# A change to a kernel

A Trainium2 kernel in raw Bass. Each change is traced through the code before it is run; then its result is given, and at the end why.

## The inputs

From the reference program:

~~~python
D_MODEL = 2048
BATCH = 1
SEQ = 512
DEPTH = 1
MIX_W = D_MODEL
ATT_W = MIX_W // 2
HEAD_DIM = 128
N_ATT_HEADS = ATT_W // HEAD_DIM
CONV_W = MIX_W // 4
CONV_TAPS = 3
POOL_W = MIX_W - ATT_W - CONV_W
POOL_WINDOWS = (2, 4, 8, 16)
POOL_GROUP = POOL_W // len(POOL_WINDOWS)
Q_BLOCK = 128
LN_EPS = 1e-5
DEEPNORM_ALPHA = (2 * DEPTH) ** 0.25
DEEPNORM_BETA = (8 * DEPTH) ** -0.25
IN_WIDTHS = (ATT_W, ATT_W, ATT_W, ATT_W, N_ATT_HEADS,
             CONV_W, CONV_W, CONV_W, CONV_W, POOL_W, POOL_W)
IN_W = sum(IN_WIDTHS)
IN_SPLITS = tuple(sum(IN_WIDTHS[:i + 1]) for i in range(len(IN_WIDTHS) - 1))
CHUNK = 64
D_MIX = D_MODEL
ATTN_WIDTH = D_MIX // 2
SSD_WIDTH = D_MIX - ATTN_WIDTH
ATTN_HEAD_DIM = 128
ATTN_Q_HEADS = ATTN_WIDTH // ATTN_HEAD_DIM
ATTN_KV_HEADS = 2
ROPE_THETA = 500000.0
ROPE_PARTIAL_DIV = 4
IDX_HEADS = 16
IDX_HEAD_DIM = 64
IDX_TOPK_MAX = 256
SSD_HEAD_DIM = 64
SSD_HEADS = SSD_WIDTH // SSD_HEAD_DIM
SSD_GROUPS = 4
SSD_STATE = 128
SSD_CONV = 4
def setup_inputs(seed=0):
    out = dict(first_inputs(seed))
    for name, value in second_inputs(seed + 1).items():
        if name != "x":
            out[name + "_2"] = value
    return out
def setup_inputs(seed=0):
    import zlib
    import numpy as np
    out = dict(_drawn_inputs(seed))
    spreads = {}
    factors = {'pool_scale': 4.027, 'conv_b_2': 8.0, 'd_skip_2': 2.692, 'ln_b_2': 5.569}
    for name, (base, spread) in spreads.items():
        noise = np.random.default_rng([zlib.crc32(name.encode()), seed]).standard_normal(out[name].shape)
        drawn = base * np.exp(spread * noise) if base else spread * noise
        out[name] = __import__('jax').numpy.asarray(drawn.astype(out[name].dtype))
    for name, factor in factors.items():
        out[name] = (out[name] * factor).astype(out[name].dtype)
    return out
~~~

## The kernel

This version passes the check below. Parts that the changes do not touch are left out, as marked.

~~~python
from contextlib import ExitStack, contextmanager
import concourse.bass as bass
from concourse import mybir
import numpy as np
P = 128
S = 512
D = 2048
QB = S // P
KT = D // P
UNIT = 1024
UK = UNIT // P
HEADS = 8
SSD_HEADS = 16
# ... lines 14 to 23 left out
T_CONV = T_HEAD1 + 4 * HEADS
T_POOL = T_CONV + 4 * 4
T_BACK1 = T_POOL + 2 * 4
T_MISC = T_BACK1 + 28
T_SSD = T_MISC + 1
T_IDX = T_SSD + 6 * GROUPS
T_KV = T_IDX + 8
T_HEAD2 = T_KV + 4
T_BACK2 = T_HEAD2 + 2 * HEADS
T_END = T_BACK2 + 16
ROUNDS = T_END // 2
HALF = D // 2
NORM_CUTS = [(0, 1024, D)] * (QB - 1) + [(0, 1024, 1536, D)]
STORED = [16 * QB, 16 * QB + 16 * (2 * QB + 1)]
# ... lines 38 to 43 stand in the diff
SPLIT = range(1, 40, 2)
STREAMED = {"A11": 0, "A12": 8, "S4": 16}
MADE_UNITS = {"A22": 0, "S2": 8, "S3": 16, "S1": 24}
MADE = 32
BLOCKS_OF = {"S3": ["C21", "C22"], "A22": ["C21"], "S2": ["C21", "C22", "C12"], "A11": ["C21", "C22", "C11", "C12"],
             "S1": ["C22", "C12"], "A12": ["C11"], "S4": ["C12"]}
FIRST_OF = {"C21": "S3", "C22": "S3", "C12": "S2", "C11": "A11"}
LAST_OF = {"C21": "A11", "C22": "S1", "C11": "A12", "C12": "S4"}
SUMMED = ["S3 0:4", "S3 4:8", "S2 0:4", "S2 4:7", "S2 7:8", "S1 0:4", "S1 4:8", "S4 0:4", "S4 4:8"]
CUT = ["S3 0:4", "S3 4:8", "S2 0:4", "S2 4:7", "S2 7:8", "S1 0:4", "S1 4:8", "S4 0:4", "S4 4:8"]
LEFT, RIGHT = slice(S // 2, S), slice(0, S // 2)
X_CUTS = [(0, 1), (1, 2)] + [(k, k + 2) for k in range(2, KT, 2)]
PC = {}
# ... lines 57 to 63 left out
        self.eng, self.sem, self.n, self.off = eng, sem, 0, 0
# ... lines 65 to 84 left out
def block_kernel(nc, x_t, x_rows, w_fg, stream, params, pool_w, ln1, ln2, rope_idx, rope_qk, out):
# ... lines 86 to 90 left out
    sums_dram = nc.dram_tensor("sums_dram", [MADE, P, UNIT], fp32, kind="Internal").ap()
    cum_dram = nc.dram_tensor("cum_dram", [HEADS, S], fp32, kind="Internal").ap()
    with ExitStack() as ctx:
        def sb(name, shape, dt=fp32):
            return ctx.enter_context(nc.sbuf_tensor(name, shape, dt))
        def sem(name):
            return ctx.enter_context(nc.semaphore(name))
# ... lines 98 to 102 left out
        raw = sb("raw", [P, 4, UNIT])
        w_hi = sb("w_hi", [P, 4, UNIT], fp32r)
        w_lo = sb("w_lo", [P, 4, UNIT], fp32r)
# ... lines 106 to 119 left out
        bias = sb("bias", [P, QB, S])
        probs = sb("probs", [P, QB, S])
        probsT_at = nc.sbuf_base
        probsT_at = nc.sbuf_base
        probsT = sb("probsT", [P, QB, S])
        wide_at = nc.sbuf_base
        wide = sb("wide", [P, D])
# ... lines 127 to 145 left out
        stats = sb("stats", [P, QB, 4, 6])
        mv = sb("mv", [P, QB, 2])
        rstd = sb("rstd", [P, QB, 2])
        top8 = sb("top8", [P, QB, 8])
        ea = sb("ea", [SSD_HEADS, 1])
        table_of = sb("table_of", [P, 1])
        late_hi = [nc.alloc_sbuf_tensor_at("late_hi0", [P, UNIT], fp32r, offset=kT_at),
                   nc.alloc_sbuf_tensor_at("late_hi1", [P, UNIT], fp32r, offset=vN_at)]
        late_lo = [nc.alloc_sbuf_tensor_at(f"late_lo{i}", [P, UNIT], fp32r, offset=raw_at + (2 + i) * 4 * UNIT) for i in range(2)]
        sum_hi = [nc.alloc_sbuf_tensor_at(f"sum_hi{i}", [P, UK, S // 2], fp32r, offset=a) for i, a in enumerate((kT_at, wide_at))]
# ... lines 156 to 166 stand in the diff
        k_hi = nc.alloc_sbuf_tensor_at("k_hi", [P, S], fp32r, offset=spare + 2 * 4 * S)
        k_lo = nc.alloc_sbuf_tensor_at("k_lo", [P, S], fp32r, offset=spare + 3 * 4 * S)
        pT_lo = nc.alloc_sbuf_tensor_at("pT_lo", [P, 3, S], fp32r, offset=spare + 4 * 4 * S)
        v_lo = nc.alloc_sbuf_tensor_at("v_lo", [P, 3, P], fp32r, offset=spare + 7 * 4 * S)
        v_hi = nc.alloc_sbuf_tensor_at("v_hi", [P, 3, P], fp32r, offset=kT_at + 4 * S)
        pT_hi = nc.alloc_sbuf_tensor_at("pT_hi", [P, 3, S], fp32r, offset=probsT_at)
        pT2_lo = [nc.alloc_sbuf_tensor_at(f"pT2_lo{j}", [P, S - P * j], fp32r, offset=wide_at + 4 * a)
                  for j, a in enumerate((0, S, 2 * S - P))]
        v2_lo = [nc.alloc_sbuf_tensor_at(f"v2_lo{g}", [P, 3, P], fp32r, offset=wide_at + 4 * (9 + 3 * g) * P) for g in range(2)]
        v2_hi = [nc.alloc_sbuf_tensor_at(f"v2_hi{g}", [P, 3, P], fp32r, offset=vN_at + 4 * S * g) for g in range(2)]
# ... lines 177 to 186 left out
        gamma = probsT[:, :, :].rearrange("p a b -> p (a b)")
        beta = wide[:, :]
        gamma1 = [kT[:, 0, :], kT[:, 1, :], rope_q[:, 0, :], rope_q[:, 1, :]]
        beta1 = [vN[:, 0, :, :].rearrange("p j n -> p (j n)"), vN[:, 1, :, :].rearrange("p j n -> p (j n)"), qT, vT]
        xdt = wide[:, 0:1024].rearrange("p (c f) -> p c f", c=QB)
        states = wide[:, 1024:2048].rearrange("p (c f) -> p c f", c=QB)
        resid = [bias, probs]
        fg_raw = vN[:, 0, 0, :].rearrange("p (k c) -> p k c", k=KT)
        def sum_src(part):
            name, k0, k1 = part[:2], int(part[3]), int(part[5])
            if name == "S1":
                return feats[:, k0:k1, RIGHT]
            if name == "S4":
# ... lines 200 to 203 left out
        def end_value(v):
            t = T_BACK2 + 14
            return 4 * (t // 2) + 2 * (t % 2) - 3 + LAST_ORDER.index(v)
        def row(r):
            return feats[:, 4 * r:4 * r + 4, :].rearrange("p a b -> p (a b)")
        def half_row(r, i):
            return row(r)[:, HALF * i:HALF * i + HALF]
        def norm_part(r, i):
            return row(r)[:, NORM_CUTS[r][i]:NORM_CUTS[r][i + 1]]
        rope_i = feats[:, 6:8, :]
        k_idx = vN[:, 1, :, :].rearrange("p j n -> p (j n)")
        blank = probs[:, 3, 0:P]
        XBC = [probs, feats]
        Z = [[probsT[:, 0, :], probsT[:, 1, :]], [feats[:, 4, :], feats[:, 5, :]]]
        LB = [rope_q[:, 0, :], rope_q[:, 1, :], vN[:, 0, :, :].rearrange("p j n -> p (j n)"), gate[:, :]]
        EB = [probsT[:, 3, :], qT[:, :], kT[:, 0, :], kT[:, 1, :]]
        SQ = [tmp[:, :], probsT[:, 2, :]]
        QI = [probs[:, 0, :], probs[:, 1, :], probs[:, 2, :], probs[:, 3, :], probsT[:, 0, :], probsT[:, 1, :],
              feats[:, 0, :], feats[:, 1, :]]
        RELU = [[vT, qT, gate], [bias[:, 0, :], vN[:, 0, :, :].rearrange("p j n -> p (j n)"), probsT[:, 3, :]]]
# ... lines 224 to 227 left out
        HALF_SETS = [B[0:2], B[2:4], [ACC[1], ACC[0]], [O, M]]
        SET_OF = [0, 1, 2, 3, 0, 1, 2, 3, 0, 1, 2, 3, 2, 3]
# ... lines 230 to 245 left out
        consts, waits_passed = sem("consts"), sem("waits_passed")
        plane_hi, planes_ready = sem("plane_hi"), sem("planes_ready")
        act_steps, dve_steps, pool_steps = sem("act_steps"), sem("dve_steps"), sem("pool_steps")
        fg_turn = sem("fg_turn")
        cum_ready, cum_turned = sem("cum_ready"), sem("cum_turned")
        cum_stored, cum_loaded = sem("cum_stored"), sem("cum_loaded")
        scores_done, logits_ready = sem("scores_done"), sem("logits_ready")
        probs_ready, probs_scaled = sem("probs_ready"), sem("probs_scaled")
        probs_turned, probsT_ready, pv_done = sem("probs_turned"), sem("probsT_ready"), sem("pv_done")
        feat_done = sem("feat_done")
# ... lines 256 to 262 stand in the diff
        resid_loaded = [sem("resid_loaded0"), sem("resid_loaded1")]
        ln_loaded, rows_taken = sem("ln_loaded"), sem("rows_taken")
        var_ready, root_ready, rstd_ready = sem("var_ready"), sem("root_ready"), sem("rstd_ready")
        rows_scaled = sem("rows_scaled")
        rest_normed, rows_summed = sem("rest_normed"), sem("rows_summed")
        rows_turned, rows_stored = sem("rows_turned"), sem("rows_stored")
        rest_scaled, act_scaled, bank_scaled = sem("rest_scaled"), sem("act_scaled"), sem("bank_scaled")
        ln1_loaded = [sem(f"ln1_loaded{db}") for db in range(4)]
        decay_kept, decay_loaded = sem("decay_kept"), [[sem(f"decay_loaded{of}{r}") for r in range(4)] for of in range(2)]
# ... lines 272 to 290 left out
        def _(sp):
            def load(m, s, made=0):
                sp.dma_start(raw[:, s, :], stream[at(4 * m + s - 2 - made), :, :].rearrange("u p n -> p (u n)"))\
                    .then_inc(raw_loaded[s], 16)
            def load_x(c):
                k0, k1 = X_CUTS[c]
                sp.dma_start(feats[:, k0:k1, :], x_t[:, k0:k1, :]).then_inc(x_loaded[c], 16)
            sp.dma_start(raw[:, 2, 0:S], stream[0:1, :, 0:S].rearrange("u p n -> p (u n)")).then_inc(half_loaded, 16)
            load_x(1)
            load_x(2)
            sp.dma_start(raw[:, 2, S:UNIT], stream[0:1, :, S:UNIT].rearrange("u p n -> p (u n)")).then_inc(raw_loaded[2], 16)
# ... lines 302 to 304 left out
            for c in range(5, len(X_CUTS)):
                load_x(c)
            load(1, 0)
            load(1, 1)
            sp.wait_ge(planes_ready, UK + 4)
            load(1, 2)
            load(1, 3)
            def load_next(m, s, made=0):
                sp.wait_ge(lo_ready, 4 * m + s - 7)
# ... lines 314 to 327 stand in the diff
                if n - 4 in SPLIT:
                    sp.wait_ge(split_ready, SPLIT.index(n - 4) + 1)
# ... lines 330 to 337 stand in the diff
                    k = first_pair + STREAMED[of] + 4 * pair + n % 4
                    src = stream[k:k + 1, :, :]
                else:
                    k = MADE_UNITS[of] + 4 * pair + n % 4
                    src = sums_dram[k:k + 1, :, :]
                sp.dma_start(raw[:, s, :], src.rearrange("u p n -> p (u n)")).then_inc(raw_loaded[s], 16)
            def load_decay(g, of, bufs):
                for r in range(4):
                    row = SSD_HEADS * of + 4 * g + r
                    sp.dma_start(bufs[r], decay_dram[row:row + 1, :].to_broadcast([P, S])).then_inc(decay_loaded[of][r], 16)
            m0, p0 = tile_at(T_SSD, 6)
            m_misc = tile_at(T_MISC, 0)[0]
            pair_tile = T_CONV + 7
            with sp.Fori(2, pair_tile // 2) as m:
# ... lines 352 to 360 stand in the diff
                load_next(m_misc, s, MADE)
            with sp.Fori(m_misc + 1, m0 + 2) as m:
                for s in range(4):
                    load_next(m, s, MADE)
            for g in range(GROUPS):
                for u in range(12):
                    if u == 2 * p0:
                        if g:
                            sp.wait_ge(ssd_mm, MM_STEPS * (g - 1) + 9)
                        else:
                            sp.wait_ge(decay_kept, 32)
# ... lines 372 to 375 left out
            with sp.Fori(m0 + 2 + 3 * GROUPS, ROUNDS) as m:
                for s in range(4):
                    load_next(m, s, MADE)
            sp.wait_ge(rows_stored, STORED[1])
        @block.gpsimd
        def _(pool):
# ... lines 382 to 395 left out
            def low_part(m, s, count=1):
                pool.wait_ge(hi_ready, 4 * m + s - 3)
                nc.gpsimd.tensor_sub(w_lo[:, s, :], raw[:, s, :], w_hi[:, s, :].bitcast(fp32)).then_inc(lo_ready, count)
# ... lines 399 to 419 left out
            low_parts(1, T_BACK1 // 2)
            low_part(T_BACK1 // 2, 0)
            low_part(T_BACK1 // 2, 1)
            for n in range(UNITS):
                tile = T_BACK1 + n // 2
# ... lines 425 to 437 left out
        def _(pe):
            def mm(o, a, b, start=True, stop=True, onto=False):
                return nc.tensor.matmul(o, a, b, start=start, stop=stop, skip_group_check=onto)
            def turn(o, a):
                k = a.shape[0]
                return nc.tensor.transpose(o, a, ident[0:k, 0:k])
            def project_first():
                parts = {0: 1, 4: 2, UK: 3}
                for e in range(KT):
                    u, k = divmod(e, UK)
# ... lines 448 to 455 left out
                    pe.wait_ge(planes_ready, e + 1)
# ... lines 457 to 466 left out
            def project(tile, acc_before, planes_cut=None, after={}):
# ... lines 468 to 470 left out
                for u in range(2):
                    s = 2 * p + u
                    pe.wait_ge(lo_ready, 4 * m + s - 3)
                    for k in range(UK):
                        e = u * UK + k
                        if planes_cut is not None:
                            pe.wait_ge(planes_ready, planes_cut(e))
# ... lines 478 to 485 left out
            def project_half(tile, half, acc_before=None, after_unit={}):
# ... lines 487 to 490 left out
                for u in range(2):
# ... lines 492 to 494 left out
                    for k in range(UK):
                        e = u * UK + k
                        if e % 4 == 0:
                            pe.wait_ge(planes_ready, 32 + 4 * (2 * half + 1) + e // 4 + 1)
# ... lines 499 to 506 left out
            def head_turn(a):
                for i in range(QB):
                    pe.wait_ge(probs_scaled, 4 * a + i + 1)
                    for j in range(i + 1):
                        last = turn(B[j][:, P * i:P * i + P], probs[:, i, P * j:P * j + P])
                last.then_inc(probs_turned, 1)
            def head_pv(a, g, dst=O):
# ... lines 514 to 518 left out
                mm(dst[:, S - P:S], vN[:, g, QB - 1, :], probsT[:, QB - 1, S - P:S], False, True).then_inc(pv_done, 1)
# ... lines 520 to 538 left out
            def attn_pv1(a):
                pe.wait_ge(v_ready, a + 1)
                if a:
                    pe.wait_ge(feat_done, a)
# ... lines 543 to 546 left out
                mm(O[:, S - P:S], vN[:, 0, QB - 1, :], probsT[:, QB - 1, S - P:S], False, True).then_inc(pv_done, 1)
# ... lines 548 to 573 left out
            project(tile_at(T_CONV, 0), T_CONV - 1)
            project(tile_at(T_CONV, 1), T_CONV)
            head_turn(a)
            project(tile_at(T_CONV, 2), T_CONV + 1)
            attn_pv1(a)
            project(tile_at(T_CONV, 3), T_CONV + 2)
            with pe.Fori(1, 4) as j:
                for t in range(4):
                    project(tile_at(T_CONV, t, j, 4), T_CONV + 4 * j + t - 1)
# ... lines 583 to 600 left out
            def left_side(of, e, i):
                if of[0] == "S":
                    return [sum_of(of, lo)[:, e, P * i:P * i + P] for lo in (False, True)]
                e += UK if of in ("A12", "A22") else 0
                rows = slice(P * i, P * i + P) if of == "A22" else slice(2 * P + P * i, 2 * P + P * i + P)
                return planes_hi[:, e, rows], planes_lo[:, e, rows]
            def unit_products(h, n, i):
                of, u, dst = HALVES[h][0], n % 4, HALF_SETS[SET_OF[h]][i][:, :]
                s = 2 * tile_at(T_BACK1, n // 2)[1] + n % 2
                for k in range(2):
                    hi, lo = w_hi[:, s, S * k:S * k + S], w_lo[:, s, S * k:S * k + S]
                    a_hi, a_lo = left_side(of, 2 * u + k, i)
# ... lines 613 to 616 left out
            def wait_unit(n):
                m, p = tile_at(T_BACK1, n // 2)
                if n in SPLIT:
                    pe.wait_ge(split_ready, SPLIT.index(n) + 1)
                else:
                    pe.wait_ge(lo_ready, 4 * m + 2 * p + n % 2 - 3)
            def project_sevens(after_unit):
                for h, (of, pair) in enumerate(HALVES):
                    if h == 2:
                        pe.wait_ge(acc_taken, T_BACK1)
                    if h == 3:
                        pe.wait_ge(feat_done, 16)
                    if h >= 4:
                        before = max(g for g in range(h) if SET_OF[g] == SET_OF[h])
                        pe.wait_ge(parts_taken, before + 1)
                    if h == len(HALVES) - 1:
                        break
                    for u in range(4):
                        n = 4 * h + u
                        wait_unit(n)
                        if of[0] == "S":
                            part = [c for c in CUT if c[:2] == of and int(c[3]) < 2 * u + 2][-1]
                            pe.wait_ge(sums_ready, CUT.index(part) + 1)
                        if of in ("A11", "A22"):
                            pe.wait_ge(planes_ready, 16 + (UK if of == "A22" else 0) + 2 * u + 2)
# ... lines 642 to 656 left out
            def project_back(blk, first, after_unit, after_row_block):
                for db in range(4):
                    if db >= 2:
                        pe.wait_ge(rows_taken, 4 * (db - 1))
                    for q in range(4 if db < 3 else 1):
                        m, p = tile_at(first, 4 * db + q)
                        for u in range(2):
                            s = 2 * p + u
                            pe.wait_ge(lo_ready, 4 * m + s - 3)
                            for k in range(2):
                                n = 4 * q + 2 * u + k
                                if db == 0:
                                    pe.wait_ge(planes_ready, 48 + n + 1)
# ... lines 670 to 688 left out
            def turn_rows(r, blocks=range(4)):
                pe.wait_ge(rows_scaled, r + 1)
                pe.wait_ge(rest_scaled, r + 1)
                for b in blocks:
                    if r == 0:
                        pe.wait_ge(parts_taken, 10)
                    elif r < 3 or b >= 2:
                        pe.wait_ge(planes_ready, 32 + 4 * (r - 1) + (b if r < 3 else b - 2) + 1)
# ... lines 697 to 709 left out
            def prepare():
                pe.wait_ge(prep_turn, 5)
                srcs = [cumT[:, :]] + [bias[0:SSD_HEADS, k, :] for k in range(4)]
# ... lines 713 to 842 left out
            pe.wait_ge(feat_done, a + 16)
            project_back(1, T_BACK2, {1: lambda: head_turn(a), 3: lambda: head_pv(a, 1, B[0])}, {})
        @block.scalar
        def _(act):
# ... lines 847 to 871 left out
            def take(tile, dst, count, func=ACT.Copy):
                m, p = tile
                act.wait_ge(unit_used, 4 * m + 2 * p + 2)
                signal(nc.scalar.activation(dst, ACC[p][:, :], func), acc_taken, count)
            def take_gate(tile, count):
                take(tile, gate[:, :], count, ACT.Silu)
            def load_table(func):
                step(nc.scalar.activation(table_of[:, :], ones[:, 0:1], func))
            def head_exps(a):
                for i in range(QB):
                    n = P * (i + 1)
                    act.wait_ge(logits_ready, 4 * a + i + 1)
                    signal(nc.scalar.activation(probs[:, i, 0:n], probs[:, i, 0:n], ACT.Exp, bias=nmax[:, i:i + 1],
# ... lines 885 to 890 left out
            def cut_early(blk, first, after_four=None):
                act.wait_ge(unit_used, 2 * first - 1)
                act.wait_ge(feat_done, 24 * blk + EARLY[blk])
# ... lines 894 to 916 left out
            for c, (k0, k1) in enumerate(X_CUTS):
# ... lines 918 to 920 left out
                if c == 2:
                    round_first(0, slice(S, UNIT), raw_loaded[2], 2)
                if c == 4:
                    round_first(1, slice(0, UNIT), raw_loaded[3], 3)
# ... lines 925 to 929 left out
            signal(nc.scalar.activation(xs, M[0:HEADS, :], ACT.Identity,
                                        bias=par[0:HEADS, PC["b_f"]:PC["b_f"] + 1]), acc_taken, 1)
# ... lines 932 to 937 left out
            signal(nc.scalar.activation(ls, ls, ACT.Ln, bias=1.0), fg_turn, 2)
# ... lines 939 to 956 left out
            for h in range(1, HEADS):
# ... lines 958 to 970 left out
                act.wait_ge(feat_done, h)
# ... lines 972 to 975 left out
            def conv_tiles(j):
                for k, dst in enumerate((qT[:, :], kT[:, 0, :], vT[:, :], gate[:, :])):
                    t = tile_at(T_CONV, k, j, 4)
                    turn_round(t)
                    if k == 0:
                        act.wait_ge(feat_done, HEADS + j)
                    take(t, dst, T_CONV + 4 * j + k + 1, ACT.Silu if k == 3 else ACT.Copy)
            for k, dst in enumerate((qT[:, :], kT[:, 0, :], vT[:, :], gate[:, :])):
                t = tile_at(T_CONV, k)
                turn_round(t)
                if k == 3:
                    act.wait_ge(feat_done, HEADS)
                take(t, dst, T_CONV + k + 1, ACT.Silu if k == 3 else ACT.Copy)
                if k == 1:
                    round_probs(HEADS - 1)
            act.wait_ge(feat_done, HEADS)
# ... lines 992 to 994 left out
            def cut_sum(part):
                name, k = part[:2], slice(int(part[3]), int(part[5]))
                if name == "S3":
                    act.wait_ge(pool_in, 3)
                if name == "S1":
                    act.wait_ge(unit_used, 2 * T_BACK1)
                if name == "S4":
                    act.wait_ge(unit_used, 2 * T_BACK1 + 8)
                act.wait_ge(planes_summed, SUMMED.index(part) + 1)
                signal(nc.scalar.activation(sum_of(name)[:, k, :], sum_src(part), ACT.Copy), sum_cut, CUT.index(part) + 1)
            def load_resid(rows_in, db):
                act.dma_start(resid[db % 2][:, :, :],
                              rows_in[:, S * db:S * db + S].rearrange("(m p) d -> p m d", p=P))\
                    .then_inc(resid_loaded[db % 2], 16)
            for n in range(4):
                t = tile_at(T_POOL, 2 * n)
                turn_round(t)
                act.wait_ge(feat_done, HEADS + 4 + n)
# ... lines 1013 to 1019 left out
                else:
                    cut_early(0, T_BACK1, lambda: round_unit(t[0] + 1, 2 * t[1]))
                take(t, padded[:, 16:16 + S], T_POOL + 2 * n + 2)
            def back_and_norm(blk, first, rows_in, after_cut):
# ... lines 1024 to 1026 left out
                def load_rows(r0, dst):
                    for r in (r0, r0 + 1):
                        act.dma_start(dst[r - r0], rows_in[P * r:P * r + P, :]).then_inc(resid_loaded[r0 // 2], 16)
                act.wait_ge(unit_used, 2 * first)
                if blk == 0:
                    round_back(3)
                    act.wait_ge(feat_done, 15)
                    for n in range(UK, 12):
                        cut_hi(n, 16 + n + 1)
                    round_back(4)
# ... lines 1037 to 1043 stand in the diff
                    round_back(8)
                    act.wait_ge(feat_done, 16)
                    cut_hi(KT - 1, 16 + KT)
                    for n in range(9, 44):
# ... lines 1048 to 1061 stand in the diff
                        if n == KT - 1:
                            turn_round(tile_at(first, 0))
                            turn_round(tile_at(first, 1))
                            act.wait_ge(feat_done, 16 * (blk + 1))
                        cut_hi(BACK_ORDER[blk][n], 16 + 32 * blk + n + 1)
                        if n in after_cut:
                            after_cut[n]()
                    act.wait_ge(rows_stored, STORED[0])
                    load_resid(rows_in, 0)
                    load_resid(rows_in, 1)
# ... lines 1072 to 1088 left out
                def root(r):
                    n = 4 * blk + r + 1
                    act.wait_ge(var_ready, n)
                    signal(nc.scalar.activation(rstd[:, r, 0:1], mv[:, r, 1:2], ACT.Sqrt, bias=EPS), root_ready, n)
                def scale_rows(r, part):
                    n = 4 * blk + r + 1
                    act.wait_ge(rstd_ready, n)
                    signal(nc.scalar.activation(part, part, ACT.Identity, bias=rstd[:, r, 1:2], scale=rstd[:, r, 0:1]),
# ... lines 1097 to 1102 left out
                def cut_turned(r, blocks=range(4)):
                    for b in blocks:
                        n, bank = 4 * r + b + 1, TURNED[r][b]
                        if b < 2:
                            act.wait_ge(rows_turned, n)
                            for k in range(4):
                                cols, e = bank[:, P * k:P * k + P], 4 * b + k
                                ins = nc.scalar.activation(cols, cols, ACT.Identity,
                                                           bias=par[:, PC["ln1_b"] + e:PC["ln1_b"] + e + 1],
# ... lines 1112 to 1118 left out
                def store_z(r):
                    act.wait_ge(rest_scaled, r + 1)
                    act.dma_start(h_rows[P * r:P * r + P, :], row(r)).then_inc(rows_stored, 16)
# ... lines 1122 to 1152 left out
            back_and_norm(0, T_BACK1, x_rows, {})
            SK = BACK_TILES
            act.wait_ge(planes_ready, 48)
            turn_round(tile_at(T_MISC, 0))
            R = [bias[0:SSD_HEADS, k, :] for k in range(4)]
# ... lines 1158 to 1160 left out
            signal(nc.scalar.activation(R[1], R[1], ACT.Ln, bias=1.0), prep_turn, 2)
# ... lines 1162 to 1172 left out
            def ssd_tile(it, k):
# ... lines 1174 to 1187 left out
                if it == GROUPS:
                    if k == 0:
                        act.wait_ge(feat_done, 16 + 2 * (it - 1))
                    take((m, p), QI[k], T_SSD - SK + n + 1)
                elif k >= 4:
                    if it >= 2:
                        act.wait_ge(feat_done, 16 + 2 * (it - 1))
# ... lines 1195 to 1201 left out
            def ssd_root(g):
                act.wait_ge(ssd_mm, squared(g))
                n = EXP_STEPS * g + 5
                signal(nc.scalar.activation(gT[:, :], M[:, :], ACT.Ln, bias=EPS, scale=1.0 / 256), ssd_exp, n)
# ... lines 1206 to 1243 left out
            act.wait_ge(feat_done, 16 + 2 * GROUPS)
# ... lines 1245 to 1271 left out
            def head_tiles2(h):
# ... lines 1273 to 1285 left out
                act.wait_ge(feat_done, 16 + 2 * GROUPS + h)
# ... lines 1287 to 1293 left out
        def _(dve):
# ... lines 1295 to 1305 left out
            def cut_lo(k, value):
                dve.wait_ge(plane_hi, value)
                signal(V.tensor_sub(planes_lo[:, k, :], feats[:, k, :], planes_hi[:, k, :].bitcast(fp32)),
                       planes_ready, value)
# ... lines 1310 to 1312 left out
            def logit_bias(a):
                dve.wait_ge(cum_loaded, 16 * (a + 1))
                for i in range(QB):
                    n = P * (i + 1)
                    step(stt(bias[:, i, 0:n], cum_rows[:, 0:n], cumN[:, i, at(a)], causal[:, S - n:S], SUB, ADD))
            def head_softmax(a):
                for i in range(QB):
                    n = P * (i + 1)
                    dve.wait_ge(scores_done, 4 * a + i + 1)
                    step(stt(probs[:, i, 0:n], B[i][:, 0:n], -SCALE, bias[:, i, 0:n], MULT, ADD))
                    signal(V.tensor_reduce(nmax[:, i:i + 1], probs[:, i, 0:n], AX, MIN), logits_ready, 4 * a + i + 1)
            def head_scale(a):
                for i in range(QB):
# ... lines 1326 to 1328 left out
                    signal(V.tensor_scalar(probs[:, i, 0:n], probs[:, i, 0:n], rinv[:, i:i + 1], None, MULT),
                           probs_scaled, 4 * a + i + 1)
            def head_finish(a, tile, count, gate_taken, src=O):
                dve.wait_ge(pv_done, a + 1)
                dve.wait_ge(acc_taken, gate_taken)
                signal(V.tensor_mul(feats[:, at(tile), :].rearrange("p a n -> p (a n)"), src[:, :], gate[:, :]),
                       feat_done, count)
            def take_v(count):
                dve.wait_ge(v_turned, count)
                dve.wait_ge(v_high, count)
                step(V.tensor_sub(v_lo[:, :, :].rearrange("p j n -> p (j n)"), M[:, 0:3 * P],
                                  v_hi[:, :, :].rearrange("p j n -> p (j n)").bitcast(fp32)))
                signal(V.tensor_copy(vN[:, 0, QB - 1, :], M[:, 3 * P:S]), v_ready, count)
# ... lines 1342 to 1345 left out
            def low_probs(a, low=lambda j: pT_lo[:, j, P * j:S]):
                dve.wait_ge(probs_turned, a + 1)
                step(V.tensor_copy(probsT[:, QB - 1, S - P:S], B[QB - 1][:, S - P:S]))
# ... lines 1349 to 1365 left out
            first_low(0, slice(S, UNIT), 2)
            for k in range(4, UK):
                cut_lo(k, k + 1)
            first_low(1, slice(0, UNIT), 3)
# ... lines 1370 to 1373 left out
            for j in range(1, 4):
                step(V.tensor_copy(probs[0:HEADS, j, :], M[32 * j:32 * j + HEADS, :]))
            dve.wait_ge(acc_taken, 1)
            for j in range(1, 4):
                step(V.tensor_add(xs, xs, probs[0:HEADS, j, :]))
            signal(stt(ls, xs, -1.0, xs, MULT, MIN), fg_turn, 1)
            dve.wait_ge(consts, 1)
            step(V.memset(probs[0:HEADS, 0, :], 1.0))
            dve.wait_ge(fg_turn, 2)
            step(stt(xs, xs, 0.0, ls, MIN, SUB))
            signal(V.tensor_tensor_scan(cumT[0:HEADS, :], probs[0:HEADS, 0, :], xs, 0.0, MULT, ADD), cum_ready, 1)
# ... lines 1385 to 1401 left out
            low_probs(a)
            head_finish(a, a, a + 1, T_HEAD1 + 4 * a + 4)
            def conv_mixer(j):
                dve.wait_ge(acc_taken, T_CONV + 4 * j + 4)
                step(V.tensor_mul(padded[:, 16:16 + S], kT[:, 0, :], vT[:, :]))
                step(V.tensor_scalar(tmp[:, :], padded[:, 14:14 + S], col("conv_w", 3 * j), None, MULT))
                for c in (1, 2):
                    step(stt(tmp[:, :], padded[:, 14 + c:14 + c + S], col("conv_w", 3 * j + c), tmp[:, :], MULT, ADD))
                step(V.tensor_mul(tmp[:, :], tmp[:, :], qT[:, :]))
# ... lines 1411 to 1432 stand in the diff
                    dve.wait_ge(plane_hi, 16 + n + 2)
                    V.tensor_sub(planes_lo[:, k, cols], feats[:, k, cols], planes_hi[:, k, cols].bitcast(fp32)).then_inc(planes_ready, 2)
                    dve.wait_ge(planes_ready, 16 + n + 2)
            def sum_planes(part):
                name, k0, k1 = part[:2], int(part[3]), int(part[5])
                a11, a21 = feats[:, k0:k1, LEFT], feats[:, k0:k1, RIGHT]
                a12, a22 = feats[:, UK + k0:UK + k1, LEFT], feats[:, UK + k0:UK + k1, RIGHT]
                s3, s2 = (sum_x[i][:, k0:k1, :] for i in (1, 0))
                if name == "S3":
                    ins = V.tensor_sub(s3, a11, a21)
                elif name == "S2":
                    ins = V.tensor_add(s2, s2, a22) if k0 == 7 else V.tensor_sub(s2, a22, s3)
                elif name == "S1":
                    ins = V.tensor_add(a21, a21, a22)
                else:
                    step(V.tensor_add(a11, a11, a12))
                    ins = V.tensor_sub(a11, a11, a21)
                signal(ins, planes_summed, SUMMED.index(part) + 1)
            def read_half(h, rows=range(2), value=None):
                of, pair = HALVES[h]
                for i in rows:
                    for block in BLOCKS_OF[of]:
                        r, db = i + (2 if block[1] == "1" else 0), 2 * pair + (block[2] == "2")
                        whole = feats[:, 4 * r + db, :]
                        kept = whole if r >= 2 else resid[r][:, db, :]
                        dst, bank = whole if LAST_OF[block] == of else kept, HALF_SETS[SET_OF[h]][i][:, :]
                        if FIRST_OF[block] == of:
                            ins = stt(dst, kept, ALPHA, bank, MULT, ADD)
                        else:
                            ins = V.tensor_add(dst, kept, bank)
                        if i == rows[-1] and block == BLOCKS_OF[of][-1]:
                            signal(ins, parts_taken, value or h + 1)
                        else:
                            step(ins)
                        if LAST_OF[block] == of:
                            step(V.bn_stats(stats[:, r, db, :], whole))
                            if of == "S1" and pair:
                                row_known(r)
            def row_known(r):
                signal(V.bn_aggr(mv[:, r, :], stats[:, r, :, :]), var_ready, r + 1)
            def half_done(h):
                dve.wait_ge(unit_used, 2 * T_BACK1 + 4 * (h + 1))
            def less_last():
                step(V.tensor_sub(sum_x[0][:, 7:8, :], feats[:, 7:8, RIGHT], feats[:, 7:8, LEFT]))
            def low_sum(part):
                name, k, n = part[:2], slice(int(part[3]), int(part[5])), CUT.index(part) + 1
                dve.wait_ge(sum_cut, n)
                signal(V.tensor_sub(sum_of(name, True)[:, k, :], sum_src(part), sum_of(name)[:, k, :].bitcast(fp32)), sums_ready, n)
            def split_low(n):
                tile = T_BACK1 + n // 2
                s = 2 * (tile % 2) + n % 2
                dve.wait_ge(hi_ready, 4 * (tile // 2) + s - 3)
                signal(V.tensor_sub(w_lo[:, s, :], raw[:, s, :], w_hi[:, s, :].bitcast(fp32)), split_ready, SPLIT.index(n) + 1)
            for of in SUMMED[:3]:
                sum_planes(of)
            less_last()
            bufs = [wide[:, 0:16 + S], wide[:, 16 + S:2 * (16 + S)]]
            for b in bufs:
                step(V.memset(b[:, 0:16], 0.0))
            for n, g in enumerate((3, 2, 1, 0)):
                w = 2 << g
                if g == 0:
                    cut_pairs(0, UK)
                    split_low(3)
                dve.wait_ge(acc_taken, T_POOL + 2 * n + 2)
                src = padded
                for lev in range(g + 1):
                    dst = bufs[lev % 2] if g else last_buf
                    sh = 1 << lev
                    step(V.tensor_add(dst[:, 16:16 + S], src[:, 16:16 + S], src[:, 16 - sh:16 - sh + S]))
                    src = dst
# ... lines 1504 to 1517 stand in the diff
                    for of in CUT[:4]:
                        low_sum(of)
            split_low(7)
            cut_pairs(12, KT)
            def back_and_norm(blk, first):
                def take_sevens():
                    dve.wait_ge(resid_loaded[0], 32)
                    half_done(0)
# ... lines 1526 to 1554 stand in the diff
                        if h < 8:
                            split_low(4 * h + 9)
                    half_done(9)
                    read_half(9)
                    scales(0)
                    scale_rest(0)
                    scales(1)
                    scale_rest(1)
                    scale_turned(0)
                    cut_turned(0)
                    half_done(10)
                    read_half(10)
                    scale_turned(1)
                    cut_turned(1)
                    half_done(11)
                    read_half(11)
                    half_done(12)
                    read_half(12)
                    dve.wait_ge(rows_summed, 1)
                    read_half(13, [0], 14)
# ... lines 1575 to 1577 left out
                    half_done(13)
                    read_half(13, [1], 15)
# ... lines 1580 to 1623 left out
                def cut_turned(r, blocks=range(4)):
                    for b in blocks:
                        n = 32 + 4 * r + b + 1
                        dve.wait_ge(plane_hi, n)
                        signal(V.tensor_sub(planes_lo[:, 4 * b:4 * b + 4, P * r:P * r + P],
                                            TURNED[r][b][:, :].rearrange("p (k n) -> p k n", k=4),
                                            planes_hi[:, 4 * b:4 * b + 4, P * r:P * r + P].bitcast(fp32)),
                               planes_ready, n)
                def finish_resid(db):
                    dve.wait_ge(resid_loaded[db % 2], 16 * (2 * blk + db // 2 + 1))
# ... lines 1634 to 1651 left out
            back_and_norm(0, T_BACK1)
# ... lines 1653 to 1670 left out
            R = [bias[0:SSD_HEADS, k, :] for k in range(4)]
# ... lines 1672 to 1704 left out
            def conv_tile(n):
                it, k = divmod(n, 6)
# ... lines 1707 to 1773 left out
            def ssd_normed(g):
                dve.wait_ge(ssd_exp, EXP_STEPS * g + 6)
                for t in range(2):
                    signal(stt(feats[:, HEADS + 2 * g + t, :], Z[g % 2][t], col("norm_w", 2 * g + t), gT[:, :],
                               MULT, MULT), feat_done, 17 + 2 * g + t)
            def sum_scores(t, blocks=range(1, QB)):
                for i in blocks:
                    for half in range(2):
# ... lines 1782 to 1785 left out
                        if t == 0 and half == 0:
                            ins = V.tensor_scalar(bias[:, i, 0:w], relu, wi, None, MULT)
                        else:
                            ins = stt(bias[:, i, 0:w], relu, wi, bias[:, i, 0:w], MULT, ADD)
# ... lines 1790 to 1799 left out
            for it in range(1, GROUPS + 1):
# ... lines 1801 to 1821 left out
                if it == 1:
                    dve.wait_ge(rope_i_loaded, 16)
                    rope(k_idx, k_idx, 64, rope_i, swap8, None, 0, bias[:, 0, :])
# ... lines 1825 to 1854 left out
            for i in range(1, QB):
                step(V.memset(bias[0:64, i, P * i + 64:P * i + P], INADMISSIBLE))
# ... lines 1857 to 1877 left out
            for r in range(TOPK // 8):
# ... lines 1879 to 1887 left out
                for i in range(1, QB):
# ... lines 1889 to 1891 left out
                    V.max(top8[:, i, :], bias[:, i, 0:n]).then_inc(keys_found, 1)
                for i in range(1, QB):
                    n = P * (i + 1)
                    dve.wait_ge(keys_found, 3 * r + i)
                    V.match_replace(bias[:, i, 0:n], top8[:, i, :], bias[:, i, 0:n], TAKEN).then_inc(keys_taken, 1)
            dve.wait_ge(keys_taken, 3 * (TOPK // 8))
            for i in range(1, QB):
                n = P * (i + 1)
                step(V.tensor_scalar(bias[:, i, 0:n], bias[:, i, 0:n], TAKEN, BIG, ALU.not_equal, MULT))
            step(V.memset(bias[:, 0, 0:P], 0.0))
            step(V.memset(bias[0:64, 0, 64:P], BIG))
# ... lines 1903 to 1945 left out
def tile_units(w, cols):
# ... lines 1947 to 1949 left out
    return t.reshape(2, UK, P, P).transpose(0, 2, 1, 3).reshape(2, P, UNIT)
def back_units(w, order):
    w = w.reshape(KT, P, 4, S)[np.asarray(order)]
    return w.reshape(KT // 2, 2, P, 4, S).transpose(3, 0, 2, 1, 4).reshape(32, P, UNIT)
def kernel(**inputs):
# ... lines 1955 to 1984 left out
    def put(name, x):
        par[:x.shape[0], PC[name]:PC[name] + x.shape[1]] = x
# ... lines 1987 to 1999 left out
    arrays = {
# ... lines 2001 to 2003 left out
        "stream": np.concatenate(tiles),
# ... lines 2005 to 2012 left out
    args = [nc.dram_tensor(f"in_{n}", v.shape, _mybir.dt.from_np(v.dtype), kind="ExternalInput").ap()
# ... lines 2014 to 2018 left out
~~~

## The check

Each version is built for the chip and then run in the instruction-level simulator with its race detector on. The run must end, and the outputs must be finite and agree with the reference within bounds. A version can fail by a data race, a semaphore race, a deadlock, NaN or inf, wrong values, a read of memory that it has not written, or a refusal by the build. The simulator fills memory that was never written with NaN and refuses most reads of bytes that still belong to an earlier tile.

## Change 1, to the kernel above

~~~diff
--- before.py
+++ after.py
@@ -38,6 +38,8 @@
 LAST_ORDER = [6, 4, 7, 5]
 ROW_UNITS = [[2, 3, 4, 6, 5, 7], [2, 3, 4, 6, 7, 5]]
 BACK_TILES = 28
+STORES_AT = [T_CONV + 9 + 2 * t for t in range(6)] + [T_CONV + 20, T_BACK1 + 1]
+LOADS_AT = [T_CONV + 10 + 2 * t for t in range(5)] + [T_CONV + 21]
 SEVEN = ["S3", "A22", "S2", "A11", "S1", "A12", "S4"]
 HALVES = [(of, pair) for of in SEVEN for pair in range(2)]
 UNITS = 4 * len(HALVES)
@@ -156,11 +158,14 @@
         sum_lo = [nc.alloc_sbuf_tensor_at(f"sum_lo{i}", [P, UK, S // 2], fp32r, offset=a) for i, a in enumerate((qT_at, probsT_at))]
         sum_x = [nc.alloc_sbuf_tensor_at(f"sum_x{i}", [P, UK, S // 2], fp32, offset=a) for i, a in enumerate((qT_at, probsT_at))]
         SUM_BUF = {"S3": 1, "S2": 0, "S4": 1}
+        pair_units = [[t[:, 2 * i:2 * i + 2, :].rearrange("p a b -> p (a b)") for t in (bias, probs) for i in range(2)],
+                      [probsT[:, 2 * i:2 * i + 2, :].rearrange("p a b -> p (a b)") for i in range(2)]
+                      + [wide[:, UNIT * i:UNIT * i + UNIT] for i in range(2)]]
+        PAIR_BUF = [0, 1, 0, 1, 0, 1, 0, 0]
         def sum_of(name, lo=False):
             if name == "S1":
                 return (planes_lo if lo else planes_hi)[:, 0:UK, RIGHT]
             return (sum_lo if lo else sum_hi)[SUM_BUF[name]][:, :, :]
-        pair_units = [t[:, 2 * i:2 * i + 2, :].rearrange("p a b -> p (a b)") for t in (bias, probs) for i in range(2)]
         spare = feats_at + HEADS * 4 * S
         q_hi = nc.alloc_sbuf_tensor_at("q_hi", [P, S], fp32r, offset=spare)
         q_lo = nc.alloc_sbuf_tensor_at("q_lo", [P, S], fp32r, offset=spare + 4 * S)
@@ -256,7 +261,9 @@
         qk_hi, qk_ready, v_high, pT_high = sem("qk_hi"), sem("qk_ready"), sem("v_high"), sem("pT_high")
         k2_high, k2_ready, q2_high, q2_ready = sem("k2_high"), sem("k2_ready"), sem("q2_high"), sem("q2_ready")
         v_turned, v_ready = sem("v_turned"), sem("v_ready")
-        pair_loaded, sums_made, sums_stored = sem("pair_loaded"), sem("sums_made"), sem("sums_stored")
+        pair_loaded = [sem("pair_loaded0"), sem("pair_loaded1")]
+        sums_stored = [sem("sums_stored0"), sem("sums_stored1")]
+        sums_made = sem("sums_made")
         planes_summed, sum_cut, sums_ready, parts_taken = sem("planes_summed"), sem("sum_cut"), sem("sums_ready"), sem("parts_taken")
         split_ready = sem("split_ready")
         pool_in, pool_done = sem("pool_in"), sem("pool_done")
@@ -314,14 +321,16 @@
                 load(m, s, made)
             first_pair = 2 * T_BACK1 - 2
             def load_pair(t):
-                sp.wait_ge(feat_done, HEADS) if t == 0 else sp.wait_ge(sums_stored, 64 * t)
-                for src, dst in zip((first_pair, stream.shape[0] - 8, first_pair + 8, first_pair + 16), pair_units):
-                    sp.dma_start(dst, stream[src + t:src + t + 1, :, :].rearrange("u p n -> p (u n)")).then_inc(pair_loaded, 16)
+                b = PAIR_BUF[t]
+                before = max([g for g in range(t) if PAIR_BUF[g] == b], default=-1)
+                sp.wait_ge(sums_stored[b], 64 * PAIR_BUF[:t].count(b)) if before >= 0 else sp.wait_ge(feat_done, HEADS)
+                for src, dst in zip((first_pair, stream.shape[0] - 8, first_pair + 8, first_pair + 16), pair_units[b]):
+                    sp.dma_start(dst, stream[src + t:src + t + 1, :, :].rearrange("u p n -> p (u n)")).then_inc(pair_loaded[b], 16)
             def store_sums(t):
                 sp.wait_ge(sums_made, t + 1)
-                for of, src in zip(("S2", "S1", "A22", "S3"), pair_units):
+                for of, src in zip(("S2", "S1", "A22", "S3"), pair_units[PAIR_BUF[t]]):
                     k = MADE_UNITS[of] + t
-                    sp.dma_start(sums_dram[k:k + 1, :, :].rearrange("u p n -> p (u n)"), src).then_inc(sums_stored, 16)
+                    sp.dma_start(sums_dram[k:k + 1, :, :].rearrange("u p n -> p (u n)"), src).then_inc(sums_stored[PAIR_BUF[t]], 16)
             def load_back(tile, u):
                 m, s = tile // 2, 2 * (tile % 2) + u
                 n = 2 * (tile - T_BACK1) + u
@@ -330,8 +339,9 @@
                 if n < 0:
                     load_next(m, s)
                     return
-                if n == 0:
-                    sp.wait_ge(sums_stored, 64 * 8)
+                if n in (0, 4):
+                    sp.wait_ge(sums_stored[0], 64 * (4 if n == 0 else 5))
+                    sp.wait_ge(sums_stored[1], 64 * 3)
                 sp.wait_ge(lo_ready, 4 * m + s - 7)
                 of, pair = HALVES[n // 4]
                 if of in STREAMED:
@@ -352,9 +362,13 @@
                 for s in range(4):
                     load_next(m, s)
             for tile in range(pair_tile, T_MISC):
-                t, store = divmod(tile - pair_tile, 2)
-                if t < 8:
-                    store_sums(t) if store else load_pair(t)
+                if tile == pair_tile:
+                    load_pair(0)
+                    load_pair(1)
+                if tile in STORES_AT:
+                    store_sums(STORES_AT.index(tile))
+                if tile in LOADS_AT:
+                    load_pair(2 + LOADS_AT.index(tile))
                 load_back(tile, 0)
                 load_back(tile, 1)
             for s in (2, 3):
@@ -1037,7 +1051,7 @@
                     for n in range(12, 15):
                         cut_hi(n, 16 + n + 1)
                     round_back(5)
-                    act.wait_ge(sums_stored, 64 * 8)
+                    act.wait_ge(sums_stored[0], 64 * 5)
                     load_rows(0, [t[:, :, :].rearrange("p a b -> p (a b)") for t in resid])
                     round_back(6)
                     round_back(7)
@@ -1048,14 +1062,16 @@
                         round_back(n)
                         if n == 11:
                             cut_sum("S2 7:8")
-                        if n == 13:
+                        if n == 17:
                             cut_sum("S1 0:4")
                             cut_sum("S1 4:8")
-                        if n == 15:
+                        if n == 20:
+                            act.wait_ge(planes_ready, 32)
+                            act.wait_ge(planes_summed, len(SUMMED))
+                            load_rows(2, [row(2), row(3)])
+                        if n == 21:
                             cut_sum("S4 0:4")
                             cut_sum("S4 4:8")
-                            act.wait_ge(planes_ready, 32)
-                            load_rows(2, [row(2), row(3)])
                 else:
                     act.wait_ge(feat_done, 16 * blk + 15)
                     for n in range(EARLY[1], KT):
@@ -1411,22 +1427,25 @@
                 signal(V.tensor_mul(feats[:, at(HEADS + j), :].rearrange("p a n -> p (a n)"), tmp[:, :], gate[:, :]),
                        feat_done, HEADS + j + 1)
             def sum_pair(u):
-                dve.wait_ge(pair_loaded, 64 * (u + 1))
-                b11, b12, b21, b22 = pair_units
+                b = PAIR_BUF[u]
+                dve.wait_ge(pair_loaded[b], 64 * (PAIR_BUF[:u].count(b) + 1))
+                b11, b12, b21, b22 = pair_units[b]
                 step(V.tensor_sub(b22, b22, b12))
                 step(V.tensor_sub(b12, b12, b11))
                 step(V.tensor_add(b11, b11, b22))
                 signal(V.tensor_sub(b21, b21, b11), sums_made, u + 1)
             conv_mixer(0)
             sum_pair(0)
-            conv_mixer(1)
             sum_pair(1)
             sum_pair(2)
-            conv_mixer(2)
+            conv_mixer(1)
             sum_pair(3)
             sum_pair(4)
+            conv_mixer(2)
+            sum_pair(5)
+            sum_pair(6)
             conv_mixer(3)
-            sum_pair(5)
+            dve.wait_ge(sums_stored[1], 64 * 3)
             def cut_pairs(start, end):
                 for n in range(start, end, 2):
                     k, cols = slice(n, n + 2), LEFT if n < UK else slice(0, S)
@@ -1504,14 +1523,14 @@
                 step(stt(tmp[:, :], src[:, 16:16 + S], 1.0 / w, padded[:, 16:16 + S], MULT, SUB))
                 step(V.tensor_mul(tmp[:, 0:w - 1], src[:, 16:16 + w - 1], par[:, PC["inv_count"]:PC["inv_count"] + w - 1]))
                 signal(V.tensor_sub(tmp[:, 0:w - 1], tmp[:, 0:w - 1], padded[:, 16:16 + w - 1]), pool_in, n + 1)
+                if n == 0:
+                    sum_pair(7)
                 if g == 0:
                     split_low(5)
                     cut_pairs(UK, 12)
                 dve.wait_ge(pool_done, n + 1)
                 signal(stt(feats[:, 12 + n, :], O[:, :], col("pool_scale", g), pool_gate, MULT, MULT),
                        feat_done, 12 + n + 1)
-                if n < 2:
-                    sum_pair(6 + n)
                 if n == 2:
                     sum_planes("S2 4:7")
                     split_low(1)
@@ -1526,29 +1545,37 @@
                     read_half(0)
                     split_low(9)
                     sum_planes("S2 7:8")
+                    half_done(1)
+                    split_low(11)
+                    low_sum("S2 7:8")
+                    read_half(1)
+                    split_low(13)
                     sum_planes("S1 0:4")
                     sum_planes("S1 4:8")
-                    half_done(1)
-                    split_low(11)
-                    read_half(1)
-                    low_sum("S2 7:8")
-                    split_low(13)
-                    sum_planes("S4 0:4")
-                    sum_planes("S4 4:8")
                     half_done(2)
                     split_low(15)
                     read_half(2)
-                    low_sum("S1 0:4")
+                    sum_planes("S4 0:4")
                     split_low(17)
-                    low_sum("S1 4:8")
+                    sum_planes("S4 4:8")
                     half_done(3)
                     split_low(19)
                     read_half(3)
+                    low_sum("S1 0:4")
+                    split_low(21)
+                    low_sum("S1 4:8")
+                    half_done(4)
+                    split_low(23)
+                    dve.wait_ge(resid_loaded[1], 32)
+                    read_half(4)
                     low_sum("S4 0:4")
-                    split_low(21)
+                    split_low(25)
+                    half_done(5)
+                    split_low(27)
+                    read_half(5)
                     low_sum("S4 4:8")
-                    dve.wait_ge(resid_loaded[1], 32)
-                    for h in range(4, 9):
+                    split_low(29)
+                    for h in range(6, 9):
                         half_done(h)
                         split_low(4 * h + 7)
                         read_half(h)
~~~

### Trace

1. The diff, hunk by hunk.
- Constants: STORES_AT and LOADS_AT, the tiles at which SP stores and loads pairs.
- Buffers: pair_units becomes two sets, set 0 = bias/probs and set 1 = probsT/wide, selected by PAIR_BUF [0,1,0,1,0,1,0,0].
- Semaphores: pair_loaded and sums_stored become one per set.
- load_pair, store_sums: index the set, and load_pair's reloads wait on per-set counts.
- load_back: waits at n = 0 and n = 4.
- SP tile loop: pairs 0 and 1 load at pair_tile, the rest by table.
- ACT: load_rows(0) waits sums_stored[0] >= 320. The S1 cut moves to n = 17, the row 2/3 load to n = 20, the S4 cut to n = 21.
- DVE: sum_pair order changes, a wait on sums_stored[1] is added, sum_pair(7) runs in pool step 0, and the first halves are reordered.

2. Shapes. UNIT is 1024. `probsT[:, 2 * i:2 * i + 2, :]` is 2 x 512 and `wide[:, UNIT * i:UNIT * i + UNIT]` is 1024 of 2048. Each set has four fp32 [128,1024] views in SBUF, on partition 0 throughout. `tensor_sub/add` on DVE and plain DMAs from SP are legal. No SBUF is added. Two semaphores are added; the total is in left-out lines.

3. SP schedule, in offsets from T_CONV. Stores 0..7 come at 9,11,13,15,17,19,20,25 (T_BACK1 = +24). Loads 2..7 come at 10,12,14,16,18,21.
- load 2 (set 0) waits sums_stored[0] >= 64; only store 0 was issued.
- load 3 waits [1] >= 64; store 1.
- load 4 waits [0] >= 128; stores 0,2.
- load 5 waits [1] >= 128; stores 1,3.
- load 6 waits [0] >= 192; stores 0,2,4.
- load 7 waits [0] >= 256; stores 0,2,4,6.
Every wait equals the full sum issued so far on that semaphore, so no later DMA's partial increments can meet it. The Trainium skill's DMA page warns of two in-flight DMAs sharing a count; these counts are full, so the warning does not bite.

4. pair_loaded: set 0 counts for u = 0,2,4,6,7 are 64,128,192,256,320; set 1 for 1,3,5 are 64,128,192. A reload is issued only after a store that waited sums_made, which follows DVE's wait. No semaphore race.

5. Is sums_dram complete before it is read? n = 0..3 read S3 units k = 16..19, pairs 0..3. The n = 0 wait (256 and 192) covers pairs 0..6. n = 4..7 read pairs 4..7, and n = 4 waits 320. Store 7 is issued at T_BACK1+1, n = 4 comes at T_BACK1+2. Later reads follow on the same sequencer. Complete.

6. Are probsT and wide free when load_pair(1) runs? `before` is -1, so it waits `feat_done, HEADS`. Head 7's feature follows `pv_done`, and PE's probsT reads precede that. The printed conv_mixer touches padded, tmp, kT, vT, qT, gate, its `conv_w` columns and its own tile of feats. Could padded or tmp lie inside wide? The pool stage already uses wide[0:1056] as bufs beside padded, and the S3 cut fills all of wide after pool_in 3 while step 3 still uses padded and tmp. They are separate. The allocation of cum_rows is left out; its printed reads (logit_bias) precede head 7's finish.

7. Release of set 1. After conv_mixer(3), `dve.wait_ge(sums_stored[1], 64 * 3)` stands before sum_planes("S3 ..") writes sum_x[1] (all 8 KiB of probsT) and before the memsets of bufs in wide. ACT's S3 cut into wide follows planes_summed, hence this wait. That closes the WAR against stores 1, 3 and 5.

8. Can DVE's order stall SP or ACT in a circle? turn_round(t) rounds tile t+2, as the printed n = 3 lambda `t[0] + 1` indicates.
- conv_mixer(1) now sits behind sum_pair(2), load at +10. SP reaches it after load_back(+9), needing low parts of +7, rounded at +5. ACT blocks only at +8 (feat_done 9+1). Fine.
- conv_mixer(2) is behind sum_pair(4), load at +14: needs low of +11, rounded at +9; ACT blocks at +12. Store 2 needs only sum_pair(2).
- conv_mixer(3) is behind sum_pair(6), load at +18: needs low of +15, rounded at +13; ACT blocks at +16.
- The DVE wait for store 5 at +19 needs low of +16, rounded at +14. Fine.

9. sum_pair(7) stands before feat_done 13, which ACT needs at pool n = 1 (tile +18). Load 7 at +21 follows load_back(+20), which needs low of +18, rounded in turn_round(+16). Store 6 at +20 needs sum_pair(6), already done. No cycle. Store 7 at +25 needs load_back(T_BACK1), whose waits are on tile T_BACK1-2 and 256/192. ACT's `sums_stored[0], 64 * 5` follows round_back(5), whose raw unit already required 320.

10. Does dropping set 1 from that ACT wait matter? load_rows(0) writes only bias and probs, which is set 0; all five stores are covered.

11. DVE/ACT order in the sevens.
- split_low(11) needs unit 7 used. ACT's cut of S2 7:8 at n = 11 needs planes_summed 5, issued earlier. low_sum then has sum_cut 5.
- S1 sums come after split_low(13) (unit 9 used, given split 9). ACT n = 17 needs unit 13 used, given split 13, then planes_summed 7. Fine.
- split_low(17) gets its hi before ACT's cut at 17. S4 sums come before split_low(19), so ACT at n = 20 finds planes_summed 9.
- split_low(21) needs unit 17, given split 17. PE at h = 4 needs sums_ready up to 5 and parts_taken 1, both done.
- split_low(23) needs ACT past the S4 cut, whose `unit_used 2*T_BACK1+8` is met by half 1.
- split_low(29) needs unit 25 (h = 6), which needs parts_taken 3, and split 25. Given.
- h = 6 takes 31,33, then 35,37, then 39. Each odd unit 9..39 occurs once, ascending.

12. Values. S1 in place is A21+A22 in RIGHT; S4 in place is A11+A12-S1 in LEFT, with RIGHT still S1. Cuts and low sums signal in CUT order 5,6,7,8,9. Does anything overwrite feats 0..7 before low_sum("S4 4:8")? read_half(0..5) write resid, plus rows 2/3 (feats 8..15) from S2 on. C21's last is A11, h = 6, after that low sum. Safe.

13. Row 2/3 load at n = 20 overwrites feats 8..15. Readers include the S2, S1 and S4 sums and the plane cuts; `planes_summed, len(SUMMED)` (9) and `planes_ready, 32` close them. DVE waits resid_loaded[1] >= 32 before read_half(4), the first use of rows 2/3. ACT issues it without needing read_half(4): unit 16 needs only parts_taken 1.

14. Weighing: the riskiest new access is the pair traffic through probsT/wide, closed at the front by `feat_done, HEADS` and at the back by `dve.wait_ge(sums_stored[1], 64 * 3)`. No fault was met in the printed lines. Remaining risk lies in hidden aliases of wide and in left-out ACT/PE lines. The forecast is a pass.

Verdict before the run: it passes the check (chance of passing: 88 in 100).

### Result

The version passed the check. It also gave the right result on a Trainium2 chip.

## Why change 1 passed

A near version failed with a semaphore race:

~~~text
SemaphoreRace: DVE (I-11267) waits for semaphore $160 sums_stored >= 384, which can be met by SP (I-257) (incremented it to 336), SP (I-258) (incremented it to 352), SP (I-259) (incremented it to 368), SP (I-260) (incremented it to 384) and also by SP (I-266) (incremented it to 400), SP (I-267) (incremented it to 416), SP (I-268) (incremented it to 432), SP (I-269) (incremented it to 448): on hardware the wait may pass after either.
~~~

From that version to this one (the hunks that bear on the fault; one other is left out):

~~~diff
--- before.py
+++ after.py
@@ -263,5 +263,6 @@
         v_turned, v_ready = sem("v_turned"), sem("v_ready")
         pair_loaded = [sem("pair_loaded0"), sem("pair_loaded1")]
-        sums_made, sums_stored = sem("sums_made"), sem("sums_stored")
+        sums_stored = [sem("sums_stored0"), sem("sums_stored1")]
+        sums_made = sem("sums_made")
         planes_summed, sum_cut, sums_ready, parts_taken = sem("planes_summed"), sem("sum_cut"), sem("sums_ready"), sem("parts_taken")
         split_ready = sem("split_ready")
@@ -323,5 +324,5 @@
                 b = PAIR_BUF[t]
                 before = max([g for g in range(t) if PAIR_BUF[g] == b], default=-1)
-                sp.wait_ge(sums_stored, 64 * (before + 1)) if before >= 0 else sp.wait_ge(feat_done, HEADS)
+                sp.wait_ge(sums_stored[b], 64 * PAIR_BUF[:t].count(b)) if before >= 0 else sp.wait_ge(feat_done, HEADS)
                 for src, dst in zip((first_pair, stream.shape[0] - 8, first_pair + 8, first_pair + 16), pair_units[b]):
                     sp.dma_start(dst, stream[src + t:src + t + 1, :, :].rearrange("u p n -> p (u n)")).then_inc(pair_loaded[b], 16)
@@ -330,5 +331,5 @@
                 for of, src in zip(("S2", "S1", "A22", "S3"), pair_units[PAIR_BUF[t]]):
                     k = MADE_UNITS[of] + t
-                    sp.dma_start(sums_dram[k:k + 1, :, :].rearrange("u p n -> p (u n)"), src).then_inc(sums_stored, 16)
+                    sp.dma_start(sums_dram[k:k + 1, :, :].rearrange("u p n -> p (u n)"), src).then_inc(sums_stored[PAIR_BUF[t]], 16)
             def load_back(tile, u):
                 m, s = tile // 2, 2 * (tile % 2) + u
@@ -340,5 +341,6 @@
                     return
                 if n in (0, 4):
-                    sp.wait_ge(sums_stored, 64 * (7 if n == 0 else 8))
+                    sp.wait_ge(sums_stored[0], 64 * (4 if n == 0 else 5))
+                    sp.wait_ge(sums_stored[1], 64 * 3)
                 sp.wait_ge(lo_ready, 4 * m + s - 7)
                 of, pair = HALVES[n // 4]
@@ -1444,5 +1446,5 @@
             sum_pair(6)
             conv_mixer(3)
-            dve.wait_ge(sums_stored, 64 * 6)
+            dve.wait_ge(sums_stored[1], 64 * 3)
             def cut_pairs(start, end):
                 for n in range(start, end, 2):
~~~

The most fragile point is DVE's wait after `conv_mixer(3)`, before the S3 plane sum overwrites probsT and the pool buffers overwrite part of wide. Stores 1, 3 and 5 must have finished reading that set.

`dve.wait_ge(sums_stored[1], 64 * 3)` is right because only those three stores raise `sums_stored[1]`: 3 x 4 DMAs x 16 = 192, its final total.

The near version used one counter and `dve.wait_ge(sums_stored, 64 * 6)`. Its message lists I-257 to I-260 reaching 384, and I-266 to I-269 going on to 448. By the counts these are stores 5 and 6. Store 6 waits for `sums_made` 7, not for store 5 to complete, so both can be in flight. Increments of store 6 could then fill the 384 while store 5 still reads probsT and wide. The rule comes from the message, and the DMA page of the Trainium skill states it too: when two DMAs in flight share one semaphore, a wait for less than their full sum can pass before the earlier one has landed. The four DMAs of one store do share a semaphore, and this is safe because the waits ask for the full sum issued.

The split counters also keep the reload waits exact: pairs 2 to 7 wait for 64, 64, 128, 128, 192 and 256, each the full sum issued on its semaphore. At n = 0 the waits are 256 and 192, and store 7 is issued only later. ACT's 320 is the final total of set 0.

The trace in hindsight. The forecast was right. Steps 3 and 7 decided it: step 3 tests the per-set counts of the reloads, and step 7 names the wait that frees probsT and wide. Neither says outright that 192 is the final total of `sums_stored[1]`, or that store 6 raises the other semaphore, which is the near version's fault; step 3's list puts store 6 in set 0, and the stores 1, 3 and 5 that steps 4 and 7 give for set 1 imply the total of 192. Step 6 left the allocation of cum_rows to left-out lines, and step 8 inferred what `turn_round` rounds from the printed lambda. The pass in the simulator and the right result on the chip show no harm from either.

To carry over. When DMA buffers are split into sets whose stores can overlap in flight, check for each wait that every increment of that semaphore which the wait does not count, another set's store included, is ordered after the wait or after the increments that it counts.
